# A change to a kernel

A Trainium2 kernel in raw Bass. Each change is traced through the code before it is run; then its result is given, and at the end why.

## The inputs

From the reference program:

~~~python
D_MODEL = 1024
BATCH = 1
SEQ = 512
DEPTH = 2
N_MEM = 256
A_HEADS = 8
A_HEAD_DIM = 64
A_WIDTH = A_HEADS * A_HEAD_DIM
KV_RANK = 128
IDX_HEADS = 8
IDX_DIM = 32
TOPK_MAX = 256
Q_BLOCK = 128
POOL_WINDOWS = (2, 4, 8, 16)
N_POOL_GROUPS = 4
POOL_GROUP = 64
POOL_WIDTH = N_POOL_GROUPS * POOL_GROUP
C_HEADS = 4
C_HEAD_DIM = 64
C_WIDTH = C_HEADS * C_HEAD_DIM
N_BRANCH = 3
REL_BUCKETS = 32
REL_MAX_DIST = 128
D_FF = 2816
EPS = 1e-6
NEG = -1e30
IN_SPLITS = (A_WIDTH, KV_RANK, IDX_HEADS * IDX_DIM, IDX_DIM, IDX_HEADS,
             POOL_WIDTH, C_WIDTH, N_BRANCH * D_MODEL)
IN_WIDTH = sum(IN_SPLITS)
kernel_name = "hybrid_dsa_pool_memattn_macaron"
_drawn_inputs = setup_inputs
def setup_inputs(seed: int = 0) -> dict:
    key = jax.random.key(seed)
    ks = jax.random.split(key, 24)
    f32 = jnp.float32
    L = DEPTH
    def nrm(k, shape, fan_in):
        return jax.random.normal(k, shape, f32) * fan_in ** -0.5
    def gain(k, shape):
        return 1.0 + 0.05 * jax.random.normal(k, shape, f32)
    return {
        "x": jax.random.normal(ks[0], (BATCH, SEQ, D_MODEL), f32),
        "mem": jax.random.normal(ks[1], (BATCH, N_MEM, D_MODEL), f32),
        "rel_bias": 0.5 * jax.random.normal(ks[2], (REL_BUCKETS, A_HEADS), f32),
        "ffn1_norm": gain(ks[3], (L, D_MODEL)),
        "ffn1_w_in": nrm(ks[4], (L, D_MODEL, 2 * D_FF), D_MODEL),
        "ffn1_w_out": nrm(ks[5], (L, D_FF, D_MODEL), D_FF),
        "mix_norm": gain(ks[6], (L, D_MODEL)),
        "w_in": nrm(ks[7], (L, D_MODEL, IN_WIDTH), D_MODEL),
        "kv_norm": gain(ks[8], (L, KV_RANK)),
        "w_uk": nrm(ks[9], (L, KV_RANK, A_HEADS, A_HEAD_DIM), KV_RANK),
        "w_uv": nrm(ks[10], (L, KV_RANK, A_HEADS, A_HEAD_DIM), KV_RANK),
        "w_pool": nrm(ks[11], (L, N_POOL_GROUPS, POOL_GROUP, POOL_GROUP), POOL_GROUP),
        "pool_scale": gain(ks[12], (L, POOL_WIDTH)),
        "mem_norm": gain(ks[13], (L, D_MODEL)),
        "w_mem_kv": nrm(ks[14], (L, D_MODEL, 2 * C_WIDTH), D_MODEL),
        "w_branch_a": nrm(ks[15], (L, A_WIDTH, D_MODEL), A_WIDTH),
        "w_branch_b": nrm(ks[16], (L, POOL_WIDTH, D_MODEL), POOL_WIDTH),
        "w_branch_c": nrm(ks[17], (L, C_WIDTH, D_MODEL), C_WIDTH),
        "w_out": nrm(ks[18], (L, D_MODEL, D_MODEL), D_MODEL),
        "ffn2_norm": gain(ks[19], (L, D_MODEL)),
        "ffn2_w_in": nrm(ks[20], (L, D_MODEL, 2 * D_FF), D_MODEL),
        "ffn2_w_out": nrm(ks[21], (L, D_FF, D_MODEL), D_FF),
        "final_norm": gain(ks[22], (D_MODEL,)),
    }
def setup_inputs(seed=0):
    import zlib
    import numpy as np
    out = dict(_drawn_inputs(seed))
    spreads = {}
    factors = {'kv_norm': 4.947, 'mem_norm': 8.0}
    for name, (base, spread) in spreads.items():
        noise = np.random.default_rng([zlib.crc32(name.encode()), seed]).standard_normal(out[name].shape)
        drawn = base * np.exp(spread * noise) if base else spread * noise
        out[name] = __import__('jax').numpy.asarray(drawn.astype(out[name].dtype))
    for name, factor in factors.items():
        out[name] = (out[name] * factor).astype(out[name].dtype)
    return out
~~~

## The kernel

This version passes the check below. Parts that the changes do not touch are left out, as marked.

~~~python
import math
from contextlib import ExitStack
import numpy as np
import concourse.bass as bass
from concourse import mybir
F32 = mybir.dt.float32
F32R = mybir.dt.float32r
ALU = mybir.AluOpType
ACT = mybir.ActivationFunctionType
AX = mybir.AxisListType
P = 128
D = 1024
T = 512
L = 2
M = 256
KD = D // P
QB = T // P
H = 8
HD = 64
R = 128
IH = 8
ID = 32
CH = 4
TOPK = 128
FF = 2816
FC = FF // P
BUCKETS = 32
# ... lines 28 to 33 left out
RAW_SLOTS, SPLIT_SLOTS, BANKS = 4, 2, 4
HALF = (12, 10)
# ... lines 36 to 38 left out
U_IN, C_IN = U_MEM + 4, C_MEM + 4
N_IN = 20
U_GBC, C_GBC = U_IN + N_IN, C_IN + N_IN
U_BA, C_BA = U_GBC + 3 * KD, C_GBC + 4 * KD
U_WO, C_WO = U_BA + KD, C_BA + KD
U_FFN2, C_FFN2 = U_WO + KD, C_WO + KD
UNITS, CHUNKS = U_FFN2 + U_FFN, C_FFN2 + C_FFN
assert UNITS % RAW_SLOTS == 0 and CHUNKS % BANKS == 0
G_MIX, G_FFN2, G_NEXT, G_MEM, G_KV, G_POOL = 0, 8, 16, 24, 32, 33
W_POOL, W_UK, W_UV, N_PAR = 35, 163, 675, 1187
K_ID, K_ONE, K_CAUSAL, K_COUNT, K_GAIN, N_CONST = 0, 128, 256, 384, 416, 424
N_SCORES = 3 * IH
NBIAS = 384
LINE = 128
# ... lines 53 to 55 left out
    for qb in range(QB):
# ... lines 57 to 77 left out
    kind, i = slot
# ... lines 79 to 93 left out
        kind, i = s
# ... lines 95 to 112 left out
            beside.append((tile, "score", scored, 0))
# ... lines 114 to 121 left out
        for _, kind, n, _ in PLAN[slot]:
# ... lines 123 to 131 left out
S_USES = s_uses()
S_INDEX = {u: n for n, u in enumerate(S_USES)}
# ... lines 134 to 139 left out
def head(n):
    return 2 * (n % 4) + n // 4
# ... lines 142 to 159 left out
def trunk(nc, xT, memT, wA, wB0, wB1, wM, wR, par, const, hot, rel, out, bias_rows):
    ctx = ExitStack()
    with ctx:
        def sb(name, shape, dt=F32, scope=ctx):
            return scope.enter_context(nc.sbuf_tensor(name, shape, dt))
        def sem(name):
            return ctx.enter_context(nc.semaphore(name))
        h = sb("h", [P, KD, T])
        u1H, u1L = sb("u1H", [P, KD, T], F32R), sb("u1L", [P, KD, T], F32R)
# ... lines 169 to 171 left out
        near_bias = sb("near_bias", [P, H, 2 * P])
        far_bias = sb("far_bias", [P, LINE // 4])
        cst = sb("cst", [P, N_CONST])
        pr = sb("pr", [P, N_PAR])
# ... lines 176 to 182 stand in the diff
        iw = sb("iw", [P, QB, IH])
        norm = sb("norm", [P, 3, QB])
# ... lines 185 to 188 left out
        with ExitStack() as ffn:
            u0H, u0L = sb("u0H", [P, KD, T], F32R, ffn), sb("u0L", [P, KD, T], F32R, ffn)
            hidH = sb("hidH", [P, HALF[0], T], F32R, ffn)
            hidL = sb("hidL", [P, HALF[0], T], F32R, ffn)
            mem = sb("mem", [P, KD, M], F32, ffn)
        with ExitStack() as mix:
            yH, yL = sb("yH", [P, KD, T], F32R, mix), sb("yL", [P, KD, T], F32R, mix)
            gate_a = sb("gate_a", [P, KD, T], F32, mix)
# ... lines 197 to 206 left out
            relu = sb("relu", [P, 2, T], F32, mix)
            picks = [None] + [sb(f"picks{b}", [P, P * (b + 1)], F32, mix) for b in range(1, QB)]
# ... lines 209 to 217 left out
        with ExitStack() as late:
            sb("hole0", [P, 2, KD, T], F32, late)
            sb("hole1", [P, KD, T], F32, late)
            part = sb("part", [P, KD, T], F32, late)
            gate_bc = sb("gate_bc", [P, 2, T], F32, late)
# ... lines 223 to 232 left out
        ident = cst[:, K_ID:K_ID + P]
        ones = cst[:, K_ONE:K_ONE + P]
        causal = cst[:, K_CAUSAL:K_CAUSAL + P]
        bias_scratch = near_bias[:, :, :].rearrange("p a t -> p (a t)")
        hot_sb = bias_scratch[0:BUCKETS, 0:NBIAS]
        rel_sb = bias_scratch[0:BUCKETS, NBIAS:NBIAS + H]
        bias_table = bias_scratch[0:H, 4 * P:4 * P + NBIAS]
        def masks(qb):
            return causal if qb == 0 else picks[qb][:, :]
        def gain(at, k):
            return pr[:, bass.ds(at + k, 1)]
        bank = [ctx.enter_context(nc.psum_tensor(f"bank{i}", [P, 512], F32)) for i in range(BANKS)]
        sbank = [ctx.enter_context(nc.psum_tensor(f"sbank{i}", [P, 512], F32)) for i in range(2)]
        tbank = ctx.enter_context(nc.psum_tensor("tbank", [P, 512], F32))
# ... lines 247 to 253 left out
        rounded = sem("rounded")
        split_done = sem("split_done")
# ... lines 256 to 264 stand in the diff
        ssq_added = sem("ssq_added")
# ... lines 266 to 272 left out
        bias_copied = sem("bias_copied")
# ... lines 274 to 276 left out
        mem_squared = sem("mem_squared")
        mem_ssq = sem("mem_ssq")
# ... lines 279 to 293 left out
        relu_ready = sem("relu_ready")
        score_added = sem("score_added")
# ... lines 296 to 298 left out
        logits_read = sem("logits_read")
# ... lines 300 to 312 left out
        gate_exp = sem("gate_exp")
# ... lines 314 to 320 stand in the diff
        scalar_step = sem("scalar_step")
        def unit_at(l, u):
            return l * UNITS + (u + 1 + SPLIT_SLOTS)
        def chunk_at(l, c):
            return l * CHUNKS + (c + 1 + BANKS)
        def apart(eng, *waits):
            waits = [(s, eng.to_reg(value)) for s, value in waits]
            eng.wait_ge(const_loaded, 16)
            for s, value in waits:
                eng.wait_ge(s, value)
        class Steps:
            def __init__(self, eng, s):
                self.eng, self.s, self.n = eng, s, 0
            def done(self, ins):
                self.n += 1
                ins.then_inc(self.s, 1)
            def wait(self):
                self.eng.wait_ge(self.s, self.n)
# ... lines 339 to 421 left out
        def _(pe):
# ... lines 423 to 440 left out
            def sum_rows(src, n, cols=T):
                pe.wait_ge(norm_taken, n)
                for b in range(cols // P):
                    mm = pe.matmul(obank[:, b:b + 1], src[:, b * P:(b + 1) * P], ones[:, 0:1], start=True, stop=True)
                mm.then_inc(norm_sum, 1)
            def spread(diag, n, cols=T):
                pe.wait_ge(norm_diag, n)
# ... lines 448 to 457 stand in the diff
                            take_unit(n)
                            free_bank(m)
                            ready = None
                            if first and i == 0:
                                def ready(k):
                                    pe.wait_ge(u_ready, l * 24 + (u_from + k + 1))
                            within = {3: lambda: spread(tb, l * 5 + norm_n)} if first and i == 2 else None
                            exact(bank[i][:, :], i % 2, [(k, k) for k in range(KD)], u0H, u0L,
                                  before=ready, within=within).then_inc(unit_used, 1)
# ... lines 467 to 473 stand in the diff
                                free_bank(l * CHUNKS + j * 4 + (c + i))
                                for part_ in range(2):
                                    take_unit(l * UNITS + j * 8 + (u + 2 * i + part_))
                                    tiles = [(t, t + half * part_) for t in range(half)]
# ... lines 478 to 490 stand in the diff
                    with pe.Fori(0, HALF[1] // 2) as j:
# ... lines 492 to 499 stand in the diff
                        free_bank(l * CHUNKS + (C_MEM + i))
# ... lines 501 to 521 left out
                    if i == 0:
                        pe.wait_ge(ssq_added, l * 24 + 16)
                        sum_rows(ssq[:, :], l * 5 + 3)
                    if i == 1:
                        spread(tb, l * 5 + 3)
                def s_bank_free(use):
                    n = S_INDEX[use]
                    if n < 2:
# ... lines 530 to 536 stand in the diff
                                   "Q": lambda: (qlat_ready, l * 8 + (2 * at - 1 + part_)),
                                   "U": lambda: (ya_ready, l * 4 + at),
                                   "B": lambda: (yb_ready, l * 2 + at)}[step]()
                def score(s):
                    qb, hd = 1 + s // IH, s % IH
                    width = P * (qb + 1)
# ... lines 543 to 702 left out
                for f in range(KD):
# ... lines 704 to 707 left out
                    exact(bank[(C_BA + f) % BANKS][:, :], (U_BA + f) % 2, [(k, k) for k in range(4)],
                          yH, yL).then_inc(unit_used, 1)
                for f in range(KD):
                    take_unit(l * UNITS + (U_WO + f))
                    free_bank(l * CHUNKS + (C_WO + f))
# ... lines 713 to 722 stand in the diff
        @block.scalar
        def _(act):
            own = Steps(act, scalar_step)
            def root(n, blocks=QB):
                act.wait_ge(norm_var, n)
                act.activation(norm[:, 1, 0:blocks], norm[:, 0, 0:blocks], ACT.Sqrt).then_inc(norm_root, 1)
# ... lines 729 to 732 left out
            for k in range(KD):
                if k % 2 == 0:
# ... lines 735 to 746 stand in the diff
                                                     ap=[bias_table.ap[0], [0, P], [1, NBIAS]])
                                  ).then_inc(bias_stored, 16)
            act.dma_start(far_bias[:, 0:H], bass.AP(tensor=rel.tensor, offset=(BUCKETS - 1) * H,
# ... lines 750 to 765 stand in the diff
                                                                  ap=[[NBIAS - 1, P], [P * NBIAS, H], [1, 2 * P]])
# ... lines 767 to 786 stand in the diff
                    act.activation(mem_hi[:, k, :], mem[:, k, :], ACT.Copy,
                                   scale=pr[:, G_MEM + k:G_MEM + k + 1]).then_inc(mem_high, 1)
                last_half(0, 8, G_MIX, u1H)
                root(l * 5 + 3)
                def exps(i):
                    kind, a, b = STEPS[i]
                    if kind == "N":
                        return
                    n = S_INDEX[("step", i, 0)]
                    src = sbank[n % 2]
                    if kind == "A":
                        m = SOFTMAX.index(i)
                        width = P * (a + 1)
# ... lines 800 to 823 left out
                    elif kind == "B":
                        act.wait_ge(s_full, l * len(S_USES) + (n + 1))
                        act.activation(yH[:, 4 + a, :], src[:, :], ACT.Copy,
                                       scale=pr[:, G_POOL + a:G_POOL + a + 1]).then_inc(yb_high, 1)
# ... lines 828 to 877 left out
                def score(s):
# ... lines 879 to 887 stand in the diff
                    for tile, what, n, _ in PLAN[at]:
                        if tile < AFTER:
                            (step if what == "step" else score)(n)
                    if at == ("in", 0):
                        act.wait_ge(evacuated, chunk_at(l, C_IN))
# ... lines 893 to 895 left out
                        act.activation(iwT, misc[ID:ID + IH, :], ACT.Copy).then_inc(ik_ready, 1)
                    if at == ("in", 1):
                        act.wait_ge(evacuated, chunk_at(l, C_IN + 1))
                        act.activation(ckv_sq, ckv[:, :], ACT.Square).then_inc(ckv_squared, 1)
# ... lines 900 to 921 left out
                for f in range(KD):
# ... lines 923 to 935 stand in the diff
            root(L * 5 + 1)
        @block.vector
        def _(dve):
            own = Steps(dve, vector_step)
            for _b in range(BANKS):
                dve.sem_inc(evacuated, 1)
            def inverse_rms(n, diag, count, blocks=QB):
                v, s, r = (norm[:, i, 0:blocks] for i in range(3))
                dve.wait_ge(norm_sum, n)
                dve.tensor_scalar(v, obank[:, 0:blocks], 1.0 / count, EPS, ALU.mult, ALU.add).then_inc(norm_var, 1)
# ... lines 946 to 963 stand in the diff
                        ins.then_inc(norm_diag, 1)
            def take_rms(n, dst, cols=T):
                dve.wait_ge(norm_spread, n)
                own.done(dve.tensor_copy(dst, obank[:, 0:cols]))
                own.wait()
                dve.sem_inc(norm_taken, 1)
            own.done(dve.memset(ssq[:, :], 0.0))
            own.wait()
            dve.wait_ge(const_loaded, 16)
            for k in range(KD):
                if k % 2 == 0:
                    dve.wait_ge(x_loaded[k // 2], 16)
                dve.wait_ge(u_high, k + 1)
                dve.scalar_tensor_tensor(u0L[:, k, :], h[:, k, :], cst[:, K_GAIN + k:K_GAIN + k + 1],
                                         u0H[:, k, :].bitcast(F32), ALU.mult, ALU.subtract).then_inc(u_ready, 1)
# ... lines 979 to 1006 stand in the diff
                    own.restart()
                    with dve.Fori(0, HALF[0] // 2) as j:
                        hidden(j, unit, chunk, hid_from)
                    if unit == 0:
                        own.done(dve.memset(ssq[:, 0:M], 0.0))
                        own.wait()
                        for k in range(KD):
# ... lines 1014 to 1020 stand in the diff
                            row = h[:, bass.ds(j * 4 + i, 1), :].rearrange("p a t -> p (a t)")
                            dve.scalar_tensor_tensor(row, bank[i][:, :], 0.5, row, ALU.mult, ALU.add
                                                     ).then_inc(evacuated, 1)
                    if unit == 0:
                        inverse_rms(l * 5 + 2, ssq, D, M // P)
                        own.restart()
                    with dve.Fori(0, HALF[1] // 2) as j:
                        hidden(j, unit + 40, chunk + 32, hid_from + HALF[0])
                    if unit == 0:
# ... lines 1030 to 1052 stand in the diff
                dve.wait_ge(unit_used, unit_at(l, 59))
                for k in range(KD):
                    ins = dve.tensor_tensor(mem[:, k, :], mem[:, k, :], mem_rms[:, :], ALU.mult)
                    if k < KD - 1:
                        own.done(ins)
                    else:
                        ins.then_inc(mem_normed, 1)
                dve.wait_ge(par_loaded, l * 16 + 16)
                for k in range(KD):
                    dve.wait_ge(mem_high, l * KD + (k + 1))
# ... lines 1063 to 1069 stand in the diff
                    dve.tensor_copy(dst, bank[i][:, 0:M]).then_inc(evacuated, 1)
                dve.wait_ge(bias_loaded, l * 16 + 16)
                dve.wait_ge(far_loaded, 16)
                mem_kv(0)
                inverse_rms(l * 5 + 3, tb, D)
# ... lines 1075 to 1079 left out
                def pick_round():
                    qb, n = 1 + rounds_done[0] // (TOPK // 8), rounds_done[0] % (TOPK // 8)
# ... lines 1082 to 1085 left out
                    own.wait()
                    if n == TOPK // 8 - 1:
                        own.done(dve.tensor_scalar(picks[qb][:, :], picks[qb][:, :], PICKED, NEG,
                                                   ALU.not_equal, ALU.mult))
                        own.wait()
# ... lines 1091 to 1094 left out
                def add_score(s):
                    qb, hd = 1 + s // IH, s % IH
# ... lines 1097 to 1114 stand in the diff
                        own.done(dve.tensor_copy(dst[:, :, 0:by], src[:, :, 0:by]))
                        own.wait()
                    if piece == 0:
                        dve.wait_ge(evacuated, chunk_at(l, C_IN + 11))
# ... lines 1119 to 1136 left out
                def logits(i):
# ... lines 1138 to 1141 left out
                    src = sbank[n % 2]
                    if kind == "A":
# ... lines 1144 to 1147 left out
                        width, near = P * (a + 1), P * max(a - 1, 0)
                        p, mask = probs[:, m % 3, :], masks(a)
                        read = l * 32 + (KIND_INDEX[i] + 1)
# ... lines 1151 to 1168 stand in the diff
                        m = SOFTMAX.index(i)
                        dve.wait_ge(s_full, l * len(S_USES) + (n + 1))
                        dve.tensor_reduce(nmax[:, m % 4, :], src[:, :].rearrange("p (a t) -> p a t", a=2), AX.X,
# ... lines 1172 to 1209 left out
                for at in SLOTS:
# ... lines 1211 to 1216 left out
                    if kind == "in":
                        off = i if i < N_IN else N_IN + 3 * ((i - N_IN) // 2) + (i - N_IN) % 2
                        cof = i if i < N_IN else N_IN + 4 * ((i - N_IN) // 2) + (i - N_IN) % 2
                        src = bank[(C_IN + cof) % BANKS][:, :]
# ... lines 1221 to 1224 left out
                        elif 4 <= i < 6:
                            dve.scalar_tensor_tensor(qc[:, i - 4, :], src, HD ** -0.5, rms[:, :], ALU.mult,
                                                     ALU.mult).then_inc(evacuated, 1)
                        else:
# ... lines 1229 to 1231 left out
                            dve.tensor_tensor(dst, src, rms[:, :], ALU.mult).then_inc(evacuated, 1)
                    else:
                        dve.wait_ge(unit_used, unit_at(l, U_GBC + 3 * i + 2))
                        c = C_GBC + 4 * i + 2
# ... lines 1236 to 1243 stand in the diff
                                          ALU.subtract).then_inc(ik_low, 1)
                        dve.wait_ge(iw_full, l + 1)
                        dve.tensor_scalar(iw[:, :, :].rearrange("p a b -> p (a b)"), tbank[:, 0:QB * IH],
                                          IH ** -0.5, None, ALU.mult).then_inc(iw_ready, 1)
                        dve.wait_ge(iw_ready, l + 1)
                        inverse_rms(l * 5 + 4, tb, R)
                    if at in (("in", 2), ("in", 3)):
                        c = i - 2
                        dve.wait_ge(iq_high, l * 2 + (c + 1))
                        for j in range(4):
                            rows = slice(ID * j, ID * j + ID)
                            dve.tensor_tensor(iq_stack[ID:2 * ID, 4 * c + j, :], iq[rows, c, P:T],
                                              iqH[rows, c, :].bitcast(F32), ALU.subtract).then_inc(iq_low, 1)
                    if at == ("in", 3):
                        take_rms(l * 5 + 4, ckv_rms)
                        dve.scalar_tensor_tensor(ckv[:, :], ckv[:, :], pr[:, G_KV:G_KV + 1], ckv_rms,
                                                 ALU.mult, ALU.mult).then_inc(ckv_ready, 1)
# ... lines 1261 to 1297 stand in the diff
                dve.scalar_tensor_tensor(gate_a[:, k, :], h[:, k, :], gain(G_NEXT, k), rms[:, :],
                                         ALU.mult, ALU.mult).then_inc(out_ready, 1)
# ... lines 1300 to 1328 left out
        after = a["ffn1_norm"][l + 1] if l + 1 < L else a["final_norm"]
# ... lines 1330 to 1352 left out
~~~

## The check

Each version is built for the chip and then run in the instruction-level simulator with its race detector on. The run must end, and the outputs must be finite and agree with the reference within bounds. A version can fail by a data race, a semaphore race, a deadlock, NaN or inf, wrong values, a read of memory that it has not written, or a refusal by the build. The simulator fills memory that was never written with NaN and refuses most reads of bytes that still belong to an earlier tile.

## Change 1, to the kernel above

~~~diff
--- before.py
+++ after.py
@@ -176,7 +176,6 @@
         rms = sb("rms", [P, T])
         mem_rms = sb("mem_rms", [P, M])
         ssq = sb("ssq", [P, T])
-        sq = sb("sq", [P, T])
         ta = sb("ta", [P, T])
         tb = sb("tb", [P, T])
         sg = sb("sg", [P, 2, T])
@@ -256,9 +255,10 @@
         unit_used = sem("unit_used")
         evacuated = sem("evacuated")
         sigmoid_ready = sem("sigmoid_ready")
+        scaled = sem("scaled")
         gated = sem("gated")
         hidden_high = sem("hidden_high")
-        hidden_ready = sem("hidden_ready")
+        h_added = sem("h_added")
         u_high = sem("u_high")
         squared = sem("squared")
         u_ready = sem("u_ready")
@@ -314,7 +314,6 @@
         gate_ready = sem("gate_ready")
         merged_sum = sem("merged_sum")
         merged_high = sem("merged_high")
-        merged_ready = sem("merged_ready")
         out_ready = sem("out_ready")
         out_stored = [sem(f"out_stored{s}") for s in range(4)]
         vector_step = sem("vector_step")
@@ -448,10 +447,10 @@
                 pe.matmul(obank[:, 0:cols], ones, diag[:, 0:cols], start=True, stop=True).then_inc(norm_spread, 1)
             pe.wait_ge(const_loaded, 16)
             pe.wait_ge(rel_loaded, 32)
-            pe.matmul(sbank[0][0:H, 0:NBIAS], rel_sb, hot_sb, start=True, stop=True
+            pe.matmul(tbank[0:H, 0:NBIAS], rel_sb, hot_sb, start=True, stop=True
                       ).then_inc(bias_full, 1)
             with pe.Fori(0, L) as l:
-                def ffn(unit, chunk, u_from, hid_from, ssq_count, norm_n):
+                def ffn(unit, chunk, u_from, ssq_count, norm_n):
                     def hidden(j, u, c, first):
                         for i in range(4):
                             n, m = l * UNITS + j * 4 + (u + i), l * CHUNKS + j * 4 + (c + i)
@@ -467,7 +466,7 @@
                             if first and i == 0:
                                 pe.wait_ge(ssq_added, l * 24 + ssq_count)
                                 sum_rows(ssq[:, :], l * 5 + norm_n)
-                    def outs(u, c, n_hid, hid):
+                    def outs(u, c, n_hid, hid_chunk):
                         half = n_hid // 2
                         with pe.Fori(0, 2) as j:
                             for i in range(4):
@@ -478,13 +477,13 @@
                                     ready = None
                                     if i == 0:
                                         def ready(k):
-                                            pe.wait_ge(hidden_ready, l * 44 + (hid + k + 1))
+                                            pe.wait_ge(evacuated, chunk_at(l, hid_chunk + 2 * k + 1))
                                     exact(bank[i][:, :], part_, tiles, hidH, hidL, first=part_ == 0,
                                           last=part_ == 1, before=ready).then_inc(unit_used, 1)
                     hidden(0, unit, chunk, True)
                     with pe.Fori(1, HALF[0] // 2) as j:
                         hidden(j, unit, chunk, False)
-                    outs(unit + 24, chunk + 24, HALF[0], hid_from)
+                    outs(unit + 24, chunk + 24, HALF[0], chunk)
                     if unit == 0:
                         pe.wait_ge(mem_ssq, l * KD + KD)
                         sum_rows(ssq[:, 0:M], l * 5 + 2, M)
@@ -492,8 +491,8 @@
                         hidden(j, unit + 40, chunk + 32, False)
                     if unit == 0:
                         spread(ssq, l * 5 + 2, M)
-                    outs(unit + 60, chunk + 52, HALF[1], hid_from + HALF[0])
-                ffn(0, 0, 0, 0, 8, 1)
+                    outs(unit + 60, chunk + 52, HALF[1], chunk + 32)
+                ffn(0, 0, 0, 8, 1)
                 for i in range(4):
                     take_unit(l * UNITS + (U_MEM + i))
                     if i < 3:
@@ -530,7 +529,7 @@
                         return n % 2, ()
                     kind, i, part_ = S_USES[n - 2]
                     if kind == "score":
-                        return n % 2, (relu_ready, l * N_SCORES + (i + 1))
+                        return n % 2, (score_added, l * N_SCORES + (i + 1))
                     step, at = STEPS[i][0], KIND_INDEX[i] + 1
                     return n % 2, {"A": lambda: (logits_read, l * 32 + at),
                                    "C": lambda: (exp_done, l * N_SOFT + (SOFTMAX.index(i) + 1)),
@@ -713,10 +712,10 @@
                     ready = None
                     if f == 0:
                         def ready(k):
-                            pe.wait_ge(merged_ready, l * KD + (k + 1))
+                            pe.wait_ge(evacuated, chunk_at(l, C_BA + k))
                     exact(bank[(C_WO + f) % BANKS][:, :], (U_WO + f) % 2, [(k, k) for k in range(KD)],
                           u1H, u1L, before=ready).then_inc(unit_used, 1)
-                ffn(U_FFN2, C_FFN2, 16, sum(HALF), 24, 5)
+                ffn(U_FFN2, C_FFN2, 16, 24, 5)
             pe.wait_ge(ssq_added, L * 24 + 8)
             sum_rows(ssq[:, :], L * 5 + 1)
             spread(tb, L * 5 + 1)
@@ -735,12 +734,12 @@
                     act.wait_ge(x_loaded[k // 2], 16)
                 act.activation(u0H[:, k, :], h[:, k, :], ACT.Copy,
                                scale=cst[:, K_GAIN + k:K_GAIN + k + 1]).then_inc(u_high, 1)
-                if k:
-                    act.wait_ge(ssq_added, k)
-                act.activation(sq[:, :], h[:, k, :], ACT.Square).then_inc(squared, 1)
+                if k >= 2:
+                    act.wait_ge(ssq_added, k - 1)
+                act.activation(sbank[k % 2][:, :], h[:, k, :], ACT.Square).then_inc(squared, 1)
                 if k == 2:
                     act.wait_ge(bias_full, 1)
-                    act.activation(bias_table, sbank[0][0:H, 0:NBIAS], ACT.Copy).then_inc(bias_copied, 1)
+                    act.activation(bias_table, tbank[0:H, 0:NBIAS], ACT.Copy).then_inc(bias_copied, 1)
                 if k == 3:
                     act.wait_ge(bias_copied, 1)
                     act.dma_start(bias_rows, bass.AP(tensor=bias_table.tensor, offset=bias_table.offset,
@@ -750,16 +749,16 @@
                                                     ap=[[0, P], [1, H]])).then_inc(far_loaded, 16)
             with act.Fori(0, L) as l:
                 def ffn(chunk, hid_from, root_n, hi, g, n_from):
-                    def hidden(j, c, hid):
+                    def hidden(j, hid):
                         for i in range(2):
-                            act.wait_ge(evacuated, chunk_at(l, c + 2 * i) + j * 4)
-                            act.activation(sg[:, 0, :], ta[:, :], ACT.Sigmoid).then_inc(sigmoid_ready, 1)
+                            act.wait_ge(scaled, l * 44 + j * 2 + (hid + i + 1))
+                            act.activation(sg[:, 0, :], bank[2 * i][:, :], ACT.Sigmoid).then_inc(sigmoid_ready, 1)
                             apart(act, (gated, l * 44 + j * 2 + (hid + i + 1)))
                             act.activation(hidH[:, bass.ds(j * 2 + i, 1), :].rearrange("p a t -> p (a t)"),
-                                           sg[:, 1, :], ACT.Copy).then_inc(hidden_high, 1)
+                                           bank[2 * i + 1][:, :], ACT.Copy).then_inc(hidden_high, 1)
                     root(l * 5 + root_n)
                     with act.Fori(0, HALF[0] // 2) as j:
-                        hidden(j, chunk, hid_from)
+                        hidden(j, hid_from)
                     if chunk == 0:
                         act.wait_ge(bias_stored, 16)
                         act.dma_start(near_bias[:, :, :], bass.AP(tensor=bias_rows.tensor, offset=P - 1,
@@ -767,20 +766,22 @@
                                       ).then_inc(bias_loaded, 16)
                         act.wait_ge(mem_loaded, l * 16 + 16)
                         for k in range(KD):
-                            if k:
-                                act.wait_ge(mem_ssq, l * KD + k)
-                            act.activation(sq[:, 0:M], mem[:, k, :], ACT.Square).then_inc(mem_squared, 1)
+                            if k >= 2:
+                                act.wait_ge(mem_ssq, l * KD + (k - 1))
+                            act.activation(sbank[k % 2][:, 0:M], mem[:, k, :], ACT.Square).then_inc(mem_squared, 1)
                         root(l * 5 + 2, M // P)
                     with act.Fori(0, HALF[1] // 2) as j:
-                        hidden(j, chunk + 32, hid_from + HALF[0])
+                        hidden(j, hid_from + HALF[0])
                 def last_half(chunk, n_from, g, hi):
-                    with act.Fori(0, KD) as k:
-                        apart(act, (evacuated, chunk_at(l, chunk + 52) + k))
-                        kk = bass.ds(k, 1)
-                        row = lambda t: t[:, kk, :].rearrange("p a t -> p (a t)")
-                        act.activation(row(hi), row(h), ACT.Copy, scale=gain(g, k)).then_inc(u_high, 1)
-                        apart(act, (ssq_added, l * 24 + k + n_from))
-                        act.activation(sq[:, :], row(h), ACT.Square).then_inc(squared, 1)
+                    with act.Fori(0, 2) as j:
+                        for i in range(4):
+                            n = l * 24 + j * 4 + (n_from + i + 1)
+                            apart(act, (h_added, n - KD))
+                            act.activation(hi[:, bass.ds(j * 4 + i, 1), :].rearrange("p a t -> p (a t)"),
+                                           bank[i][:, :], ACT.Copy, scale=gain(g, j * 4 + i)).then_inc(u_high, 1)
+                            apart(act, (evacuated, chunk_at(l, chunk + 52 + i) + j * 4), (ssq_added, n - 2))
+                            act.activation(sbank[i % 2][:, :], h[:, bass.ds(j * 4 + i, 1), :].rearrange("p a t -> p (a t)"),
+                                           ACT.Square).then_inc(squared, 1)
                 ffn(0, 0, 1, u1H, G_MIX, 8)
                 act.wait_ge(mem_normed, l + 1)
                 for k in range(KD):
@@ -879,9 +880,7 @@
                     width = P * (2 + s // IH)
                     n = S_INDEX[("score", s, 0)]
                     act.wait_ge(s_full, l * len(S_USES) + (n + 1))
-                    if s >= 2:
-                        act.wait_ge(score_added, l * N_SCORES + (s - 1))
-                    act.activation(relu[:, s % 2, 0:width], sbank[n % 2][:, 0:width], ACT.Relu,
+                    act.activation(sbank[n % 2][:, 0:width], sbank[n % 2][:, 0:width], ACT.Relu,
                                    scale=ID ** -0.5).then_inc(relu_ready, 1)
                 for at in SLOTS:
                     kind, i = at
@@ -923,13 +922,15 @@
                     act.activation(gate_a[:, f, :], gate_a[:, f, :], ACT.Sigmoid).then_inc(gate_ready, 1)
                 for f in range(KD):
                     act.wait_ge(merged_sum, l * KD + (f + 1))
-                    act.activation(u1H[:, f, :], (tb, sg)[0][:, :], ACT.Copy).then_inc(merged_high, 1)
+                    act.activation(u1H[:, f, :], bank[(C_BA + f) % BANKS][:, :], ACT.Copy).then_inc(merged_high, 1)
                 for k in range(KD):
+                    src = bank[(C_WO + k) % BANKS][:, :]
+                    act.wait_ge(h_added, l * 24 + (8 + k + 1))
+                    act.activation(u0H[:, k, :], src, ACT.Copy,
+                                   scale=pr[:, G_FFN2 + k:G_FFN2 + k + 1]).then_inc(u_high, 1)
                     act.wait_ge(evacuated, chunk_at(l, C_WO + k))
-                    act.activation(u0H[:, k, :], h[:, k, :], ACT.Copy,
-                                   scale=pr[:, G_FFN2 + k:G_FFN2 + k + 1]).then_inc(u_high, 1)
-                    act.wait_ge(ssq_added, l * 24 + (16 + k))
-                    act.activation(sq[:, :], h[:, k, :], ACT.Square).then_inc(squared, 1)
+                    act.wait_ge(ssq_added, l * 24 + (16 + k - 1))
+                    act.activation(sbank[k % 2][:, :], h[:, k, :], ACT.Square).then_inc(squared, 1)
                 ffn(C_FFN2, sum(HALF), 5, u0H, G_NEXT, 24)
                 last_half(C_FFN2, 24, G_NEXT, u0H)
                 own.restart()
@@ -946,18 +947,17 @@
                 dve.wait_ge(norm_root, n)
                 own.done(dve.reciprocal(r, s))
                 own.wait()
-                own.done(dve.tensor_tensor(s, r, r, ALU.mult))
-                own.wait()
-                own.done(dve.tensor_tensor(s, s, v, ALU.mult))
+                for b in range(blocks):
+                    own.done(dve.tensor_scalar(s[:, b:b + 1], r[:, b:b + 1], r[:, b:b + 1], v[:, b:b + 1],
+                                               ALU.mult, ALU.mult))
                 own.wait()
                 own.done(dve.tensor_scalar(s, s, -0.5, 1.5, ALU.mult, ALU.add))
-                own.wait()
-                own.done(dve.tensor_tensor(r, r, s, ALU.mult))
                 own.wait()
                 for b in range(blocks):
                     if b == blocks - 1:
                         own.wait()
-                    ins = dve.tensor_scalar(diag[:, b * P:(b + 1) * P], ident, r[:, b:b + 1], None, ALU.mult)
+                    ins = dve.tensor_scalar(diag[:, b * P:(b + 1) * P], ident, r[:, b:b + 1], s[:, b:b + 1],
+                                            ALU.mult, ALU.mult)
                     if b < blocks - 1:
                         own.done(ins)
                     else:
@@ -979,28 +979,28 @@
                 dve.wait_ge(squared, k + 1)
                 if k:
                     dve.wait_ge(ssq_added, k)
-                dve.tensor_tensor(ssq[:, :], ssq[:, :], sq[:, :], ALU.add).then_inc(ssq_added, 1)
+                dve.tensor_tensor(ssq[:, :], sbank[k % 2][:, :], ssq[:, :], ALU.add).then_inc(ssq_added, 1)
             own.restart()
             with dve.Fori(0, L) as l:
                 def ffn(unit, chunk, hid_from, norm_n):
                     def hidden(j, u, c, hid):
                         for i in range(2):
                             n = l * 44 + j * 2 + (hid + i + 1)
+                            a, b = bank[2 * i][:, :], bank[2 * i + 1][:, :]
                             dve.wait_ge(unit_used, unit_at(l, u + 2 * i) + j * 4)
-                            dve.tensor_tensor(ta[:, :], bank[2 * i][:, :], rms[:, :], ALU.mult).then_inc(evacuated, 1)
+                            dve.tensor_tensor(a, a, rms[:, :], ALU.mult).then_inc(scaled, 1)
                             dve.wait_ge(unit_used, unit_at(l, u + 2 * i + 1) + j * 4)
-                            dve.tensor_tensor(tb[:, :], bank[2 * i + 1][:, :], rms[:, :], ALU.mult
-                                              ).then_inc(evacuated, 1)
-                            dve.wait_ge(evacuated, chunk_at(l, c + 2 * i + 1) + j * 4)
+                            own.done(dve.tensor_tensor(b, b, rms[:, :], ALU.mult))
                             dve.wait_ge(sigmoid_ready, n)
-                            own.done(dve.tensor_tensor(ta[:, :], ta[:, :], sg[:, 0, :], ALU.mult))
+                            dve.tensor_tensor(ta[:, :], a, sg[:, 0, :], ALU.mult).then_inc(evacuated, 1)
                             own.wait()
-                            dve.tensor_tensor(sg[:, 1, :], ta[:, :], tb[:, :], ALU.mult).then_inc(gated, 1)
+                            dve.wait_ge(evacuated, chunk_at(l, c + 2 * i) + j * 4)
+                            dve.tensor_tensor(b, b, ta[:, :], ALU.mult).then_inc(gated, 1)
                             dve.wait_ge(hidden_high, n)
                             kk = bass.ds(j * 2 + i, 1)
-                            dve.tensor_tensor(hidL[:, kk, :].rearrange("p a t -> p (a t)"), sg[:, 1, :],
+                            dve.tensor_tensor(hidL[:, kk, :].rearrange("p a t -> p (a t)"), b,
                                               hidH[:, kk, :].rearrange("p a t -> p (a t)").bitcast(F32),
-                                              ALU.subtract).then_inc(hidden_ready, 1)
+                                              ALU.subtract).then_inc(evacuated, 1)
                         own.restart()
                     inverse_rms(l * 5 + norm_n, tb, D)
                     take_rms(l * 5 + norm_n, rms[:, :])
@@ -1014,7 +1014,8 @@
                             dve.wait_ge(mem_squared, l * KD + (k + 1))
                             if k:
                                 dve.wait_ge(mem_ssq, l * KD + k)
-                            dve.tensor_tensor(ssq[:, 0:M], ssq[:, 0:M], sq[:, 0:M], ALU.add).then_inc(mem_ssq, 1)
+                            dve.tensor_tensor(ssq[:, 0:M], sbank[k % 2][:, 0:M], ssq[:, 0:M], ALU.add
+                                              ).then_inc(mem_ssq, 1)
                     with dve.Fori(0, 2) as j:
                         for i in range(4):
                             dve.wait_ge(unit_used, unit_at(l, unit + 24 + 2 * i + 1) + j * 8)
@@ -1030,23 +1031,24 @@
                         take_rms(l * 5 + 2, mem_rms[:, :], M)
                     dve.wait_ge(evacuated, chunk_at(l, chunk + 51))
                     own.done(dve.memset(ssq[:, :], 0.0))
-                def finish_h(k, ps, c, scale, n, g, hi, lo):
+                def finish_h(k, ps, sq, scale, n, g, hi, lo):
                     row = (lambda t: t[:, k, :]) if isinstance(k, int) else (
                         lambda t: t[:, bass.ds(k, 1), :].rearrange("p a t -> p (a t)"))
-                    dve.scalar_tensor_tensor(row(h), ps, scale, row(h), ALU.mult, ALU.add).then_inc(evacuated, 1)
-                    dve.wait_ge(evacuated, c)
+                    dve.scalar_tensor_tensor(ps, ps, scale, row(h), ALU.mult, ALU.add).then_inc(h_added, 1)
+                    dve.wait_ge(h_added, n - KD)
                     dve.wait_ge(u_high, n)
-                    dve.scalar_tensor_tensor(row(lo), row(h), gain(g, k), row(hi).bitcast(F32),
+                    dve.scalar_tensor_tensor(row(lo), ps, gain(g, k), row(hi).bitcast(F32),
                                              ALU.mult, ALU.subtract).then_inc(u_ready, 1)
+                    dve.tensor_copy(row(h), ps).then_inc(evacuated, 1)
                     dve.wait_ge(squared, n)
                     dve.wait_ge(ssq_added, n - 1)
-                    dve.tensor_tensor(ssq[:, :], ssq[:, :], sq[:, :], ALU.add).then_inc(ssq_added, 1)
-                def last_half(unit, chunk, n_from, g, hi, lo):
+                    dve.tensor_tensor(ssq[:, :], sq, ssq[:, :], ALU.add).then_inc(ssq_added, 1)
+                def last_half(unit, n_from, g, hi, lo):
                     own.restart()
                     with dve.Fori(0, 2) as j:
                         for i in range(4):
                             dve.wait_ge(unit_used, unit_at(l, unit + 60 + 2 * i + 1) + j * 8)
-                            finish_h(j * 4 + i, bank[i][:, :], chunk_at(l, chunk + 52 + i) + j * 4, 0.5,
+                            finish_h(j * 4 + i, bank[i][:, :], sbank[i % 2][:, :], 0.5,
                                      l * 24 + j * 4 + (n_from + i + 1), g, hi, lo)
                 ffn(0, 0, 0, 1)
                 dve.wait_ge(mem_loaded, l * 16 + 16)
@@ -1063,7 +1065,7 @@
                     dve.scalar_tensor_tensor(mem_lo[:, k, :], mem[:, k, :], pr[:, G_MEM + k:G_MEM + k + 1],
                                              mem_hi[:, k, :].bitcast(F32), ALU.mult, ALU.subtract
                                              ).then_inc(mem_ready, 1)
-                last_half(0, 0, 8, G_MIX, u1H, u1L)
+                last_half(0, 8, G_MIX, u1H, u1L)
                 def mem_kv(i):
                     dve.wait_ge(unit_used, unit_at(l, U_MEM + (i if i < 2 else 3)))
                     dst = kc[:, i, :] if i < 2 else vc[:, i - 2, :]
@@ -1097,18 +1099,18 @@
                     width = P * (qb + 1)
                     dve.wait_ge(relu_ready, l * N_SCORES + (s + 1))
                     w = iw[:, qb, hd:hd + 1]
+                    src = sbank[S_INDEX[("score", s, 0)] % 2]
                     if hd == 0:
-                        dve.tensor_scalar(picks[qb][:, :], relu[:, s % 2, 0:width], w, None, ALU.mult
-                                          ).then_inc(score_added, 1)
+                        own.done(dve.tensor_scalar(picks[qb][:, 0:qb * P], src[:, 0:qb * P], w, None, ALU.mult))
+                        dve.scalar_tensor_tensor(picks[qb][:, qb * P:width], src[:, qb * P:width], w, causal,
+                                                 ALU.mult, ALU.add).then_inc(score_added, 1)
+                        own.wait()
                     else:
                         dve.wait_ge(score_added, l * N_SCORES + s)
-                        dve.scalar_tensor_tensor(picks[qb][:, :], relu[:, s % 2, 0:width], w, picks[qb][:, :],
+                        dve.scalar_tensor_tensor(picks[qb][:, :], src[:, 0:width], w, picks[qb][:, :],
                                                  ALU.mult, ALU.add).then_inc(score_added, 1)
                     if hd == IH - 1:
                         dve.wait_ge(score_added, l * N_SCORES + (s + 1))
-                        last = picks[qb][:, qb * P:(qb + 1) * P]
-                        own.done(dve.tensor_tensor(last, last, causal, ALU.add))
-                        own.wait()
                 def window_means(piece):
                     def widen(dst, src, by):
                         own.done(dve.tensor_tensor(dst[:, :, by:T], src[:, :, by:T], src[:, :, 0:T - by], ALU.add))
@@ -1151,18 +1153,16 @@
                         dve.wait_ge(s_full, l * len(S_USES) + (n + 1))
                         if m >= 3:
                             dve.wait_ge(t_full, l * N_SOFT + (m - 2))
-                        ins = dve.tensor_tensor(p[:, near:width], src[:, near:width],
-                                                near_bias[:, head(b), 2 * P - (width - near):2 * P], ALU.add)
+                        own.done(dve.tensor_tensor(src[:, near:width], src[:, near:width],
+                                                   near_bias[:, head(b), 2 * P - (width - near):2 * P], ALU.add))
                         if near:
-                            own.done(ins)
-                            dve.scalar_tensor_tensor(p[:, 0:near], src[:, 0:near], far_bias[:, head(b):head(b) + 1],
-                                                     mask[:, 0:near], ALU.add, ALU.add).then_inc(logits_read, 1)
-                            own.wait()
-                        else:
-                            ins.then_inc(logits_read, 1)
+                            own.done(dve.scalar_tensor_tensor(p[:, 0:near], src[:, 0:near],
+                                                              far_bias[:, head(b):head(b) + 1], mask[:, 0:near],
+                                                              ALU.add, ALU.add))
+                        own.wait()
+                        dve.tensor_tensor(p[:, near:width], src[:, near:width], mask[:, near:width], ALU.add
+                                          ).then_inc(logits_read, 1)
                         dve.wait_ge(logits_read, read)
-                        own.done(dve.tensor_tensor(p[:, near:width], p[:, near:width], mask[:, near:width], ALU.add))
-                        own.wait()
                         dve.tensor_reduce(nmax[:, m % 4, 0:1], p[:, 0:width], AX.X, ALU.max, negate=True
                                           ).then_inc(logit_max, 1)
                     elif kind == "C":
@@ -1236,8 +1236,11 @@
                         dve.wait_ge(gate_exp, l * 16 + (2 * i + 2))
                         dve.tensor_tensor(ta[:, :], bank[c % BANKS][:, :], gate_bc[:, 0, :], ALU.mult
                                           ).then_inc(evacuated, 1)
-                        dve.tensor_tensor(tb[:, :], bank[(c + 1) % BANKS][:, :], gate_bc[:, 1, :], ALU.mult
-                                          ).then_inc(evacuated, 1)
+                        last = bank[(c + 1) % BANKS][:, :]
+                        own.done(dve.tensor_tensor(last, last, gate_bc[:, 1, :], ALU.mult))
+                        own.wait()
+                        dve.wait_ge(evacuated, chunk_at(l, c))
+                        dve.tensor_tensor(part[:, i, :], last, ta[:, :], ALU.add).then_inc(evacuated, 1)
                     if at == ("in", 2):
                         dve.wait_ge(ik_ready, l * 3 + 3)
                         dve.tensor_tensor(ik_stack[2 * ID:3 * ID, :], misc[0:ID, :], ik_stack[0:ID, :].bitcast(F32),
@@ -1261,37 +1264,32 @@
                     for tile, _, n, n_picks in PLAN[at]:
                         if tile == AFTER:
                             step(n, n_picks)
-                    if kind == "bc":
-                        dve.wait_ge(evacuated, chunk_at(l, c + 1))
-                        own.done(dve.tensor_tensor(part[:, i, :], ta[:, :], tb[:, :], ALU.add))
-                        own.wait()
                     if at in MEANS_AT:
                         window_means(MEANS_AT[at])
                 def merged_low(f):
                     dve.wait_ge(merged_high, l * KD + (f + 1))
-                    dve.tensor_tensor(u1L[:, f, :], tb[:, :], u1H[:, f, :].bitcast(F32), ALU.subtract
-                                      ).then_inc(merged_ready, 1)
+                    dve.tensor_tensor(u1L[:, f, :], bank[(C_BA + f) % BANKS][:, :], u1H[:, f, :].bitcast(F32),
+                                      ALU.subtract).then_inc(evacuated, 1)
                 for f in range(KD):
+                    merged = bank[(C_BA + f) % BANKS][:, :]
                     dve.wait_ge(unit_used, unit_at(l, U_BA + f))
-                    if f:
-                        dve.wait_ge(merged_sum, l * KD + f)
                     dve.wait_ge(gate_ready, l * KD + (f + 1))
-                    dve.tensor_tensor(ta[:, :], bank[(C_BA + f) % BANKS][:, :], gate_a[:, f, :], ALU.mult
-                                      ).then_inc(evacuated, 1)
+                    own.done(dve.tensor_tensor(merged, merged, gate_a[:, f, :], ALU.mult))
                     if f:
                         merged_low(f - 1)
-                        dve.wait_ge(merged_ready, l * KD + f)
-                    dve.wait_ge(evacuated, chunk_at(l, C_BA + f))
-                    dve.tensor_tensor(tb[:, :], ta[:, :], part[:, f, :], ALU.add).then_inc(merged_sum, 1)
+                    own.wait()
+                    if f == 0:
+                        dve.wait_ge(evacuated, chunk_at(l, C_BA - 1))
+                    dve.tensor_tensor(merged, merged, part[:, f, :], ALU.add).then_inc(merged_sum, 1)
                 merged_low(KD - 1)
                 own.done(dve.memset(ssq[:, :], 0.0))
                 own.restart()
                 for k in range(KD):
                     dve.wait_ge(unit_used, unit_at(l, U_WO + k))
-                    finish_h(k, bank[(C_WO + k) % BANKS][:, :], chunk_at(l, C_WO + k), 1.0,
+                    finish_h(k, bank[(C_WO + k) % BANKS][:, :], sbank[k % 2][:, :], 1.0,
                              l * 24 + (16 + k + 1), G_FFN2, u0H, u0L)
                 ffn(U_FFN2, C_FFN2, sum(HALF), 5)
-                last_half(U_FFN2, C_FFN2, 24, G_NEXT, u0H, u0L)
+                last_half(U_FFN2, 24, G_NEXT, u0H, u0L)
             inverse_rms(L * 5 + 1, tb, D)
             take_rms(L * 5 + 1, rms[:, :])
             for k in range(KD):
~~~

### Trace

1. Hunks in order.
 - `sq` (SBUF `[P, T]`) goes. Semaphores `scaled` and `h_added` arrive; `hidden_ready` and `merged_ready` go.
 - The startup bias matmul and its copy move from `sbank[0]` to `tbank`.
 - PE `ffn`, `outs` and the output projection wait on `evacuated` instead of the removed semaphores. The bank wait after a score moves from `relu_ready` to `score_added`.
 - ScalarE squares go to `sbank[k % 2]`. Sigmoid, `hidH`, `hi` and the merged copy read `bank[...]`. Relu works in place in `sbank`.
 - `inverse_rms` folds two steps into pointer scalars.
 - VectorE `hidden`, `finish_h`, `logits`, the "bc" slot and the merge work in place in PSUM; `add_score` reads `sbank`.

2. `tbank`. The matmul fills it and increments `bias_full`; ScalarE copies it out at k=2 and waits for `bias_copied` at k=3. Does a later `tbank` write meet that read? The next visible filling is the `iw` one, read after `iw_full`. It depends on `iwT`, which ScalarE writes with `ik_ready`, far behind its own `bias_copied` wait. The PE wait on `iwT` is in omitted lines, but the data needs it. The move also takes PE off `sbank[0]`, which square k=0 now writes.

3. Opening squares. k=0 and k=1 write `sbank[0]` and `sbank[1]` unwaited; k=2 waits `ssq_added` >= 1, k=7 waits >= 6. VectorE's add k waits `squared` >= k+1 and increments `ssq_added` to k+1. So square 2 meets add 0 finished: no bank is shared at one time. Two increments of `squared` may be pending, but the Trainium skill's PSUM page calls the ScalarE queue strict FIFO, so the first count belongs to square 0. The add has one PSUM input and one SBUF input, which is legal.

4. Memory squares. k=0,1 have no wait. Who last read `sbank`? At l=0 it was the opening adds; at l=1 it was `last_half` of layer 0. ScalarE has already passed `root(l * 5 + 1)`, whose `norm_var` follows `norm_sum`, which PE gives only after `ssq_added` >= l*24+8. Closed for both layers. `last_half` then writes `sbank[0]` after `root(l * 5 + 2, ...)`, which lies behind all eight `mem_ssq`.

5. `inverse_rms`. `s` becomes r*r*v per block, then 1.5-0.5s, then diag = ident*r*s. The products match the old order up to rounding. Each stage has `own.wait()` before its reader. Both pointer scalars are F32. May the next `root` overwrite `s` while diag reads it? The next `norm_var` comes from a later VectorE instruction, after `norm_spread` and `take_rms`, so the diag reads are finished.

6. `hidden`, first trip j=0, i=0: a=bank[0], b=bank[1]. VectorE scales a, `scaled`=1. ScalarE waits `scaled` >= 1 and reads bank[0] for the sigmoid, while VectorE waits for unit 1 and scales bank[1]: separate banks. VectorE then waits `sigmoid_ready`, reads a into `ta`, `evacuated` for chunk 0. `own.wait()` covers b; the `evacuated` wait covers `ta`. b *= ta, `gated`; ScalarE reads b into `hidH`; VectorE waits `hidden_high`, writes `hidL`, `evacuated` for chunk 1.
 - PE may refill bank[1] only after that last increment, which follows ScalarE's read.
 - Can the sigmoid of i=1 overwrite `sg[:, 0, :]` early? It follows ScalarE's `gated` wait, behind the `ta` product.
 - Middle, j=3, i=1, first half: n=8, chunk 14 for a. Last of half two: j=4, i=1, hid=12 gives 22; FFN2 starts at 22 and ends at 44, so l*44 is right.
 - Every product has one PSUM input, and all PSUM writes are F32.

7. `outs`. Tile k of a half has chunks 2k and 2k+1; `chunk_at(l, hid_chunk + 2 * k + 1)` is the `hidL` increment. k=0 gives chunk+1, k=11 gives chunk+23, just before chunk+24. `hidH` is ordered through VectorE's `hidden_high` wait. Half two: chunk+32 plus 2*9+1 is chunk+51, matching VectorE's own wait there. Does `hidH` of half two overwrite tiles PE still reads? `scaled` follows `unit_used` of later matmuls, and the TensorE page says matmuls complete in program order.

8. `finish_h`. `h_added` has 24 counts per layer: n-8 gives 1..8 for `last_half(0)`, 9..16 for the output projection, 17..24 for the last. ScalarE waits the same numbers: `n - KD`, and `l * 24 + (8 + k + 1)`. Trip k=0 of the first: n=9, `h_added` 1, ScalarE copies bank[0] to `u1H` (`u_high` 9), VectorE writes lo, then copies to `h` with `evacuated`.
 - ScalarE squares `h` after `evacuated` and after `ssq_added` >= n-2 = 7. At k=2 it needs 9, which add k=0 gives. VectorE waits `squared` 9 and `ssq_added` 8. No cycle: ScalarE's next copy needs `h_added` 2, issued after add k=0.
 - Can PE overwrite bank[0] while lo reads it? The copy behind lo is the one that increments, and VectorE's page says the next op does not start until the pipe empties; its queue is FIFO. ScalarE's read is behind `u_high`.
 - j=1, i=3 gives n=16 and chunk+59, the last of 60. Correct.

9. First `sbank` uses by PE in a layer: `s_bank_free` returns no wait for n < 2. Could they meet square reads? PE waits `ssq_added` >= l*24+16 at memory unit i == 0, after add n=16. Closed. In the other direction, the projection squares come after `h_added` 9, which depends on the merge and on every attention result; those are read before the branch matmuls finish.

10. Scores. PE fills `sbank`, relu is in place, VectorE reads, `score_added` frees it. Dropping the ScalarE `score_added` wait is safe, as the scores no longer write `relu`. At hd=0 the first part is `own.done`; the second, in FIFO order, carries `score_added`, then `own.wait()`. qb is at least 1, so `0:qb*P` is not empty. The causal term is now added first: -1e30 plus small products stays -1e30 in fp32, the same as before.
 - Does the later release close a cycle? PE's use n+2 needs `add_score` of use n. Placement of `add_score` before the slot's bank wait is in omitted lines. ScalarE shows steps and scores of tiles below AFTER ahead of its slot work, and logits steps already require a VectorE release of the same banks. No printed line makes VectorE wait on the later use first.

11. `logits` "A". Near part in place, far part into `p`, `own.wait()`, then near plus mask into `p` with `logits_read`, waited before the reduce. At a=0, near=0, mask is `causal`; at a=3, near=256, width=512. Every `src` reader precedes the PE release.

12. "bc". ta, then last *= gate, `own.wait()`, `evacuated` wait on chunk c, then `part[:, i, :]` increments chunk c+1. Counts keep order. `part` is written ahead of the slot's AFTER steps now. It overlays mix storage whose layout is partly omitted, so a late reader there cannot be excluded or shown. `gate_bc` is still released only by later counts.

13. Merge. f=0: product, `own.wait()`, wait on `C_BA - 1` = C_GBC+31, the last part write. `merged_sum` lets ScalarE read the bank; `merged_low(0)` runs at f=1 and increments chunk C_BA. f=4 needs that chunk, already given at f=1. `merged_low(7)` gives C_BA+7, which PE's k=7 needs. No cycle, and banks f and f-1 differ.

14. Weighing: no fault follows from the printed lines. The riskiest new access is the square into `sbank`, closed by `ssq_added - 2` and by PE's wait for l*24+16. Residual doubt lies in omitted lines: the score order and the overlay under `part`. The forecast is a pass.

Verdict before the run: it passes the check (chance of passing: 82 in 100).

### Result

The version passed the check. It also gave the right result on a Trainium2 chip.

## Why change 1 passed

A near version failed with a data race:

~~~text
PsumBankConflict: PSUM bank conflict (core 0): DVE READ(bank0) and the earlier Activation READ(bank0) both use PSUM bank 0, partitions 0-31, and nothing orders them: the earlier instruction is Activation instruction #88 and engine DVE is only synchronized with Activation instructions through #87.
Prior Instruction I-6162 : ACT Activation wait:S[ssq_added]>=R[Activation_tmp_6158] out=[dt.float32@sbank0_set:[[512, 128], [1, 512]]] in=[dt.float32@bank0_set:[[512, 128], [1, 512]], 0, 1, 0] func=ActivationFunctionType.Square  update:S[squared]++1
[cut]
~~~

From that version to this one (the hunks that bear on the fault; 2 others are left out):

~~~diff
--- before.py
+++ after.py
@@ -780,6 +780,7 @@
                             act.activation(hi[:, bass.ds(j * 4 + i, 1), :].rearrange("p a t -> p (a t)"),
                                            bank[i][:, :], ACT.Copy, scale=gain(g, j * 4 + i)).then_inc(u_high, 1)
-                            apart(act, (ssq_added, n - 2))
-                            act.activation(sbank[i % 2][:, :], bank[i][:, :], ACT.Square).then_inc(squared, 1)
+                            apart(act, (evacuated, chunk_at(l, chunk + 52 + i) + j * 4), (ssq_added, n - 2))
+                            act.activation(sbank[i % 2][:, :], h[:, bass.ds(j * 4 + i, 1), :].rearrange("p a t -> p (a t)"),
+                                           ACT.Square).then_inc(squared, 1)
                 ffn(0, 0, 1, u1H, G_MIX, 8)
                 act.wait_ge(mem_normed, l + 1)
@@ -928,8 +929,9 @@
                     act.activation(u0H[:, k, :], src, ACT.Copy,
                                    scale=pr[:, G_FFN2 + k:G_FFN2 + k + 1]).then_inc(u_high, 1)
+                    act.wait_ge(evacuated, chunk_at(l, C_WO + k))
                     act.wait_ge(ssq_added, l * 24 + (16 + k - 1))
-                    act.activation(sbank[k % 2][:, :], src, ACT.Square).then_inc(squared, 1)
+                    act.activation(sbank[k % 2][:, :], h[:, k, :], ACT.Square).then_inc(squared, 1)
                 ffn(C_FFN2, sum(HALF), 5, u0H, G_NEXT, 24)
-                last_half(24, G_NEXT, u0H)
+                last_half(C_FFN2, 24, G_NEXT, u0H)
                 own.restart()
             root(L * 5 + 1)
@@ -1038,6 +1040,6 @@
                     dve.scalar_tensor_tensor(row(lo), ps, gain(g, k), row(hi).bitcast(F32),
                                              ALU.mult, ALU.subtract).then_inc(u_ready, 1)
+                    dve.tensor_copy(row(h), ps).then_inc(evacuated, 1)
                     dve.wait_ge(squared, n)
-                    dve.tensor_copy(row(h), ps).then_inc(evacuated, 1)
                     dve.wait_ge(ssq_added, n - 1)
                     dve.tensor_tensor(ssq[:, :], sq, ssq[:, :], ALU.add).then_inc(ssq_added, 1)
~~~

The riskiest place is `finish_h`, where VectorE and ScalarE both use `bank[i]`. VectorE writes the sum in place and signals `h_added`. ScalarE copies the bank into `hi`, and VectorE waits `u_high` before its `lo` subtraction reads the bank. VectorE then runs `dve.tensor_copy(row(h), ps).then_inc(evacuated, 1)`. ScalarE's square waits for that count and reads `h` in SBUF, so the only ScalarE read of the bank is the copy that `u_high` signals.

In the near version the square read the bank directly: I-6162 has `in=` bank0, `out=` sbank0, and a wait on `ssq_added` only. That wait holds a register, which fits the loop in `last_half`; the projection's wait, which depends on `l`, could hold one too. VectorE was synchronized through Activation #87, the square is named as the earlier instruction, and the message says #88 was unordered. The DVE read is not named; likely it is the `lo` subtraction, which waited for `u_high` but not for `squared`. The near `tensor_copy` stood behind `squared`; here it moves ahead of that wait and frees the square to read `h`.

The deciding rule stands in the message and in the Trainium skill's PSUM page: two engines may not access one bank and quadrant at once, reads against reads included.

The trace in hindsight. The forecast was right. Step 8 decided it: the square reads `h` after `evacuated`, and ScalarE's bank read is "behind u_high". Step 14 ranked another access, the square into `sbank`, as the riskiest.

Step 8 is false where it says "the next op does not start until the pipe empties": the Vector page adds that an op which is not held starts earlier. The strict FIFO queue and the increment on the later copy remain.

The other numbers recount correctly. Step 10 (score order) and step 12 (the storage under `part`) rested on left-out lines, and step 2's wait on `iwT` was unseen. The simulator pass settles these for the check, and the chip run gave the right result.

To carry over. When a change makes ScalarE and VectorE work on a matmul result in place in PSUM, check every pair of their accesses to that bank, reads against reads included, for a wait that orders them. A square moved to read the bank needs such a wait just as a write does.
